# A change to a kernel

A Trainium2 kernel in raw Bass. Each change is traced through the code before it is run; then its result is given, and at the end why.

## The inputs

From the reference program:

~~~python
D_MODEL = 1024
BATCH = 1
SEQ = 256
DEPTH = 1
MLSTM_HEADS = 4
MLSTM_WIDTH = D_MODEL
MLSTM_HEAD_DIM = MLSTM_WIDTH // MLSTM_HEADS
MLSTM_CHUNK = 64
CONV_WIDTH = 4
ATTN_PATTERNS = ((128, 1), (512, 4), (2048, 16))
ATTN_GROUP_HEADS = 4
ATTN_HEAD_DIM = 128
ATTN_HEADS = ATTN_GROUP_HEADS * len(ATTN_PATTERNS)
ATTN_WIDTH = ATTN_HEADS * ATTN_HEAD_DIM
ATTN_OUT_WIDTH = ATTN_GROUP_HEADS * ATTN_HEAD_DIM
ATTN_BLOCK = 128
ALIBI_MAX_BIAS = 8.0
N_EXPERTS = 16
N_EXPERT_GROUPS = 4
EXPERTS_PER_GROUP = N_EXPERTS // N_EXPERT_GROUPS
TOP_K = 2
D_FF_EXPERT = 512
IN_SPLITS = (MLSTM_WIDTH, MLSTM_WIDTH, MLSTM_WIDTH, MLSTM_WIDTH, 2 * MLSTM_HEADS,
             ATTN_WIDTH, ATTN_WIDTH, ATTN_WIDTH, D_MODEL, D_MODEL)
IN_COLS = sum(IN_SPLITS)
EPS = 1e-6
kernel_name = "hybrid_mlstm_dilated_alibi_moe_block"
_drawn_inputs = setup_inputs
def setup_inputs(seed: int = 0) -> dict:
    key = jax.random.key(seed)
    ks = jax.random.split(key, 24)
    nrm = lambda k, shape, s: jax.random.normal(k, shape, jnp.float32) * s
    D, H = D_MODEL, MLSTM_HEADS
    i_b = nrm(ks[5], (DEPTH, H), 0.1)
    f_b = jnp.linspace(3.0, 6.0, H, dtype=jnp.float32)[None, :] + nrm(ks[6], (DEPTH, H), 0.1)
    return {
        "x": nrm(ks[0], (BATCH, SEQ, D), 1.0),
        "c": nrm(ks[1], (BATCH, D), 1.0),
        "ada_w": nrm(ks[2], (DEPTH, D, 6 * D), 0.5 * D ** -0.5),
        "ada_b": nrm(ks[3], (DEPTH, 6 * D), 0.02),
        "w_in": nrm(ks[4], (DEPTH, D, IN_COLS), D ** -0.5),
        "mlstm_conv": nrm(ks[7], (DEPTH, CONV_WIDTH, 2 * MLSTM_WIDTH), CONV_WIDTH ** -0.5),
        "mlstm_gate_b": jnp.concatenate([i_b, f_b], axis=-1),
        "mlstm_norm_g": 1.0 + nrm(ks[8], (DEPTH, MLSTM_WIDTH), 0.02),
        "w_branch_m": nrm(ks[9], (DEPTH, MLSTM_WIDTH, D), MLSTM_WIDTH ** -0.5),
        "w_branch_a": nrm(ks[10], (DEPTH, ATTN_OUT_WIDTH, D), ATTN_OUT_WIDTH ** -0.5),
        "w_out": nrm(ks[11], (DEPTH, D, D), D ** -0.5),
        "router_w": nrm(ks[12], (D, N_EXPERTS), D ** -0.5),
        "router_b": nrm(ks[13], (N_EXPERTS,), 0.01),
        "w_gate_e": nrm(ks[14], (DEPTH, N_EXPERTS, D, D_FF_EXPERT), D ** -0.5),
        "w_up_e": nrm(ks[15], (DEPTH, N_EXPERTS, D, D_FF_EXPERT), D ** -0.5),
        "w_down_e": nrm(ks[16], (DEPTH, N_EXPERTS, D_FF_EXPERT, D), D_FF_EXPERT ** -0.5),
        "norm_mix_g": 1.0 + nrm(ks[17], (DEPTH, D), 0.02),
        "norm_ffn_g": 1.0 + nrm(ks[18], (DEPTH, D), 0.02),
        "final_norm_g": 1.0 + nrm(ks[19], (D,), 0.02),
    }
def setup_inputs(seed=0):
    import zlib
    import numpy as np
    out = dict(_drawn_inputs(seed))
    spreads = {}
    factors = {'mlstm_norm_g': 8.0, 'norm_mix_g': 5.663, 'norm_ffn_g': 2.811, 'final_norm_g': 2.838}
    for name, (base, spread) in spreads.items():
        noise = np.random.default_rng([zlib.crc32(name.encode()), seed]).standard_normal(out[name].shape)
        drawn = base * np.exp(spread * noise) if base else spread * noise
        out[name] = __import__('jax').numpy.asarray(drawn.astype(out[name].dtype))
    for name, factor in factors.items():
        out[name] = (out[name] * factor).astype(out[name].dtype)
    return out
~~~

## The kernel

This version passes the check below. Parts that the changes do not touch are left out, as marked.

~~~python
import math
from contextlib import ExitStack
import concourse.bass as bass
from concourse import mybir
ALU = mybir.AluOpType
ACT = mybir.ActivationFunctionType
F32 = mybir.dt.float32
F32R = mybir.dt.float32r
I32 = mybir.dt.int32
AX_X = mybir.AxisListType.X
P = 128
D = 1024
KT = D // P
T = 256
TT = T // P
NB = 512
KB = 4
EPS = 1e-6
NEG = -1e30
MH, MD = 4, 256
AH, AD, AG = 12, 128, 3
AM = AH // AG
PATTERNS = ((128, 1), (512, 4), (2048, 16))
NE, FF = 16, 512
GROUPS, PER = 4, 4
SLOTS = 64
VISITS = T // SLOTS
RAW, RING = 4, 3
IF_AT = 4 * D
IF_N = 2 * MH
IN_GROUPS = (
# ... lines 32 to 40 left out
GROUP_LIST = IN_GROUPS + [("bm", 0, True), ("bm", NB, True), ("ba", 0, True), ("ba", NB, True),
                          ("wo", 0, False), ("wo", NB, False)]
EARLY = 3
BLOCKS = [(_g, _h * KB, _h == 0, _h == 1) for _h in range(2) for _g in range(EARLY)]
# ... lines 45 to 48 left out
LAST_BLOCK = {g: b for b, (g, _, _, end) in enumerate(BLOCKS) if end}
NBLK = len(BLOCKS)
BLK_IN = 2 * len(IN_GROUPS)
AHEAD = RING - 1
CONV_AT = {3: (0, 0), 4: (0, 1), 5: (1, 0), 6: (1, 1), 7: (2, 0), 8: (3, 0), 9: (3, 1), 10: (2, 1)}
WIF_AT = 6
GATES_AT, CUMSUM_AT, GATE_T_AT, GATE_BACK_AT = 9, 11, 12, 13
SCORE_M_AT = [14 + 2 * h for h in range(MH)]
VALUE_M_AT = [15 + 2 * h for h in range(MH)]
M_SCALE_AT = 22
MASKS_AT = 24
SCORE_A_AT = [28, 31, 34, 37]
TURN_A_AT = [30, 33, 36, 39]
VALUE_A_AT = [31, 34, 37, 40]
M_OUT_AT = 35
M_TURN_AT = [BLK_IN - 2, BLK_IN - 1]
FFN_COL_AT, SHIFT_LOGIT_AT = (42, 43), 44
BCAST_AT = {45: 0, 46: 3}
ADA_FIRST = 8
ADA_REST = 16
ADA_AT = {s: ADA_FIRST + i for i, s in enumerate([12, 13, 14, 15, 17, 18, 19, 21, 22, 23, 25, 26, 27, 30, 33, 36])}
FIRST = ([("ada", a) for a in range(4)] + [("w", 0), ("w", 1), ("ada", 4), ("ada", 5), ("w", 2), ("ada", 6), ("ada", 7),
                                           ("w", 3)])
STREAM = [item for item in FIRST if item[0] == "w"]
# ... lines 73 to 77 left out
POS = {item: n for n, item in enumerate(STREAM)}
QUADS = NE // 4
PAIRS = NE // 2
RSLOTS = 19
CHUNKS = 2 * PAIRS * 6
PARTS = [(matrix, half) for matrix in ("gate", "up", "down") for half in range(2)]
NPART = len(PARTS)
def build(nc, A, out):
    with ExitStack() as ctx:
        base = (nc.sbuf_base + 63) // 64 * 64
        ctx.enter_context(nc.sbuf_tensor("arena", [P, (nc.sbuf_usable_end - base) // 4 - 32], F32))
        K = 1024
        def at(name, kib, shape, dt=F32):
            return nc.alloc_sbuf_tensor_at(name, shape, dt, offset=base + int(kib * K))
        small_at = [192 * K]
        def small(name, shape, dt=F32):
            n = 4
            for s in shape[1:]:
                n *= s
            t = nc.alloc_sbuf_tensor_at(name, shape, dt, offset=base + small_at[0])
            small_at[0] += (n + 31) // 32 * 32
            assert base + small_at[0] <= nc.sbuf_usable_end - 256, (name, small_at[0])
            return t
        def sem(name):
            return ctx.enter_context(nc.semaphore(name))
# ... lines 103 to 132 left out
        ring = [at(f"ring{i}", k, [P, KB * FF]) for i, k in enumerate(
            [140, 148, 192, 96, 176, 80, 88] + last_raw[0:2] + [112, 104] + last_raw[2:4]
            + [32 + 8 * ((NBLK - 3) % RING), 56 + 8 * ((NBLK - 3) % RING), 32 + 8 * ((NBLK - 2) % RING),
               56 + 8 * ((NBLK - 2) % RING), 32 + 8 * ((NBLK - 1) % RING), 56 + 8 * ((NBLK - 1) % RING)])]
# ... lines 137 to 140 left out
        xg_hi = at("xg_hi", 120, [P, TT, D], F32R)
# ... lines 142 to 145 left out
        last_squares = at("last_squares", 138, [P, NB])
        y_hi_e = at("y_hi_e", 164, [P, D], F32R)
# ... lines 148 to 150 left out
        he_t = at("he_t", 172, [P, FF // P, 2 * SLOTS])
        scat = [at("scat0", 174, [P, T], F32R), at("scat1", 175, [P, T], F32R)]
        result = at("result", 120, [P, TT, D])
        fin_g = at("fin_g", 188, [P, D])
# ... lines 155 to 177 left out
        st = small("st", [P, 40])
# ... lines 179 to 191 left out
        many = small("many", [P, 2])
        many_i = small("many_i", [P, 2], I32)
        ps = [ctx.enter_context(nc.psum_tensor(f"ps{i}", [P, 512], F32)) for i in range(8)]
# ... lines 195 to 201 left out
        consts_ready, acc_zero = sem("consts_ready"), sem("acc_zero")
        pool_step, act_step, dve_step = sem("pool_step"), sem("act_step"), sem("dve_step")
        pe_side, act_side, dve_side = sem("pe_side"), sem("act_side"), sem("dve_side")
        qk_ready = sem("qk_ready")
        x_again, fin_loaded = sem("x_again"), sem("fin_loaded")
        ring_loaded = [sem(f"ring_loaded{i}") for i in range(RSLOTS)]
        chunk_used = sem("chunk_used")
        xg_split = sem("xg_split")
        onehot_ready, slots_turned, gathered, xe_act, xe_dve, scat_ready, scattered = (sem(n) for n in (
            "onehot_ready", "slots_turned", "gathered", "xe_act", "xe_dve", "scat_ready", "scattered"))
        sg_ready, he_ready, he_turned, he_t_ready, y_out, y_hi_ready, y_split = (sem(n) for n in (
            "sg_ready", "he_ready", "he_turned", "he_t_ready", "y_out", "y_hi_ready", "y_split"))
        moe_done, out_ready, stored = (sem(n) for n in ("moe_done", "out_ready", "stored"))
        order = {"pe": [], "act": [], "dve": []}
        def plan():
            pe, act, dve = order["pe"], order["act"], order["dve"]
            pe += ["vec_t", "x_t", "mod_col0"]
            act += ["c_silu", "x_ss", "x_sqrt", "x_norm", "x_up"] + [f"u_hi0_{k}" for k in range(KB)]
            dve += ["x_var", "x_rms", "vec", "chan0", "u_f32_0"] + [f"u_lo0_{k}" for k in range(KB)]
# ... lines 221 to 276 left out
                if s == LAST_BLOCK[25]:
                    dve += ["x1_0"]; act.append("x1_ss0")
                if s == LAST_BLOCK[25] + 1:
                    pe.append("x1_turn0"); act.append("x1_turned0")
            pe += ["wo_t0", "x1_turn1_t0", "x1_turn1_t1", "logits", "rank_sums"]
            act += ["x1_ss1_t0", "x1_turned1_t0", "x1_ss1_t1", "x1_turned1_t1", "x1_sqrt", "scores", "xg_hi0", "xg_hi1"]
            dve += ["x1_1_t0", "x1_1_t1", "x1_var", "x1_rms", "logits_all", "picked", "ranks", "many",
                    "x2_var0", "x2_var1"]
            act += ["x2_ss0", "x2_sqrt0", "x2_ss1", "x2_sqrt1"]
        plan()
        side_sem = {"pe": pe_side, "act": act_side, "dve": dve_side}
        where = {n: (e, i + 1) for e, names in order.items() for i, n in enumerate(names)}
        made = {"pe": 0, "act": 0, "dve": 0}
        def after(eng, *events):
            for e in events:
                engine, count = where[e]
                eng.wait_ge(side_sem[engine], count)
        def event(ins, name):
            engine, count = where[name]
            made[engine] += 1
            assert made[engine] == count, (name, made[engine], count)
            ins.then_inc(side_sem[engine], 1)
        def stepper(eng, s):
            count = [0]
            def step(ins):
                count[0] += 1
                ins.then_inc(s, 1)
                eng.wait_ge(s, count[0])
            return step
        conv_order = [g for g, half in CONV_AT.values() if half == 1]
        def evac_engine(g):
            return "dve" if GROUP_LIST[g][0] in ("qk", "bm", "ba", "wo") else "act"
        def banks_of(g):
            n = g if g < EARLY else (g - EARLY) % 2
            return 2 * n, 2 * n + 1
        def evacuated(eng, g):
            e = evac_engine(g)
            groups = [x for x in range(len(GROUP_LIST)) if evac_engine(x) == e]
            if e == "dve":
                groups = conv_order + groups[len(conv_order):]
            eng.wait_ge(evac_dve if e == "dve" else evac_act, groups.index(g) + 1)
        def raw_here(eng, item):
            n = POS[item]
            eng.wait_ge(raw_loaded[n % RAW], 16 * (n // RAW + 1))
            return raw[n % RAW]
        def used_up(eng, item):
            kind, n = item
            if kind == "w":
                eng.wait_ge(lo_ready, n + 1)
            else:
                eng.wait_ge(ada_done, n + 1)
        def block_source(item):
            kind, n = item
            if kind == "ada":
                h, k = (n - ADA_FIRST) // KT, (n - ADA_FIRST) % KT
                return A["ada_w"][0].rearrange("(p k) (a n) -> p k a n", k=KT, n=NB)[:, k, KB * (h + 1):KB * (h + 2), :]
            g, k0, _, _ = BLOCKS[n]
            name, c, _ = GROUP_LIST[g]
            w = {"bm": "w_branch_m", "ba": "w_branch_a", "wo": "w_out"}.get(name, "w_in")
            return A[w][0].rearrange("(k p) n -> p k n", p=P)[:, k0:k0 + KB, c:c + NB]
        def hm_bank(h, k):
            return ps[(0, 1, 4, 5)[2 * h + k // 2]][:, (k % 2) * T:(k % 2 + 1) * T]
# ... lines 339 to 341 left out
        def _(sp):
# ... lines 343 to 345 left out
            def load(slot, p, part, e):
                matrix, half = PARTS[part]
                w = matrices[matrix][(2 * p + e) % NE].rearrange("(k p) n -> p k n", p=P)
                k = w.shape[1] // 2
                sp.dma_start(ring[slot][:].rearrange("p (k n) -> p k n", k=k), w[:, half * k:(half + 1) * k, :]
                             ).then_inc(ring_loaded[slot], 16)
            def load_chunk(n):
                load(n % RSLOTS, n // (2 * NPART), n // 2 % NPART, n % 2)
# ... lines 354 to 394 left out
                    used_up(sp, ("w", NBLK - 13 + n))
                if n in (13, 15, 17):
                    sp.wait_ge(block_done, NBLK - 2 + (n - 13) // 2)
                load_chunk(n)
            after(sp, "logits")
            sp.dma_start(fin_g[:], A["final_norm_g"].rearrange("(a n) -> a n", a=1).broadcast_to([P, D])).then_inc(fin_loaded, 16)
            for n in range(RSLOTS, CHUNKS):
                sp.wait_ge(chunk_used, n - RSLOTS + 1)
                load_chunk(n)
            after(sp, "many")
            again = sp.value_load(many_i[0:1, 0:1], min_val=0, max_val=1)
            with sp.If(again == 1):
                with sp.Fori(0, VISITS - 1) as v:
                    for p in range(PAIRS):
                        sp.wait_ge(chunk_used, CHUNKS * v + (CHUNKS + 2 * p * NPART))
                        for part in range(NPART):
                            for e in range(2):
                                load(2 * part + e, p, part, e)
            for t in range(TT):
                for h in range(2):
                    sp.wait_ge(out_ready, 2 * t + h + 1)
                    sp.dma_start(out[0, t * P:(t + 1) * P, h * NB:(h + 1) * NB], result[:, t, h * NB:(h + 1) * NB]
                                 ).then_inc(stored, 16)
            sp.wait_ge(stored, 32 * TT)
        @block.gpsimd
        def _(pool):
            step = stepper(pool, pool_step)
            step(nc.gpsimd.memset(ones[:], 1.0))
            step(nc.gpsimd.memset(neg_tri[:], 0.0))
            nc.gpsimd.affine_select(out=ident[:], in_=neg_tri[:], compare_op=ALU.not_equal, fill=1.0, base=0,
                                    pattern=[[-1, P]], channel_multiplier=1).then_inc(consts_ready, 1)
            nc.gpsimd.affine_select(out=tri_le[:], in_=ones[:], compare_op=ALU.is_ge, fill=0.0, base=0,
                                    pattern=[[1, P]], channel_multiplier=-1).then_inc(consts_ready, 1)
            pool.wait_ge(consts_ready, 2)
            nc.gpsimd.affine_select(out=neg_tri[:], in_=neg_tri[:], compare_op=ALU.is_ge, fill=NEG, base=0,
                                    pattern=[[1, P]], channel_multiplier=-1).then_inc(consts_ready, 1)
            nc.gpsimd.iota(dist_i, pattern=[[-1, T]], base=P, channel_multiplier=1).then_inc(consts_ready, 1)
            nc.gpsimd.memset(mod[:], 0.0).then_inc(acc_zero, 1)
            after(pool, "a_prob3")
            nc.gpsimd.iota(slot_id, pattern=[[1, SLOTS]], base=0, channel_multiplier=0,
                           allow_small_or_imprecise_dtypes=True).then_inc(consts_ready, 1)
            nc.gpsimd.affine_select(out=tri_lt, in_=ones[:], compare_op=ALU.is_ge, fill=0.0, base=-1,
                                    pattern=[[1, P]], channel_multiplier=-1).then_inc(consts_ready, 1)
        @block.scalar
        def _(act):
            A_ = nc.scalar.activation
            step = stepper(act, act_step)
            def split_hi(b):
                src = raw_here(act, ("w", b))
                if b == 2:
                    act.wait_ge(ada_done, 5)
                if b >= RING:
                    act.wait_ge(block_done, b - RING + 1)
                nc.scalar.copy(hi[b % RING][:], src[:]).then_inc(hi_ready, 1)
# ... lines 449 to 473 left out
            def u_split_hi(j):
                after(act, "x_up", f"chan{j}")
                for k in range(KB * j, KB * (j + 1)):
                    ins = A_(u_hi[:, k, :], x_t[:, k, :], ACT.Identity, scale=chan[:, 2, k:k + 1], bias=chan[:, 0, k:k + 1])
                event(ins, f"u_hi{j}")
# ... lines 479 to 607 left out
            for t in range(TT):
                event(A_(xg_hi[:, t, :], x_res[:, t, :], ACT.Copy, scale=st[:, 14 + t:15 + t]), f"xg_hi{t}")
            def fill_xe(kb, cols, bank):
                for kk in (2 * kb, 2 * kb + 1):
                    ins = A_(xe_t[:, kk, 0:cols], ps[bank][:, (kk % 2) * T:(kk % 2) * T + cols], ACT.Identity,
                             scale=ffn_col[:, 1, kk:kk + 1], bias=ffn_col[:, 0, kk:kk + 1])
                ins.then_inc(xe_act, 1)
            def gate_silu(n):
                act.wait_ge(chunk_used, 2 * (n * NPART + 2))
                A_(sg[:], ps[4][:], ACT.Silu).then_inc(sg_ready, 1)
            def turn_out(n):
                act.wait_ge(he_turned, n + 1)
                nc.scalar.copy(he_t[:], ps[6][:].rearrange("p (k s) -> p k s", k=FF // P)).then_inc(he_t_ready, 1)
            def round_y(n):
                for h in range(2):
                    act.wait_ge(y_out, 2 * n + 1 + h)
                    nc.scalar.copy(y_hi_e[:, h * NB:(h + 1) * NB], y_e[:, h * NB:(h + 1) * NB]).then_inc(y_hi_ready, 1)
            for kb in (0, 2):
                act.wait_ge(gathered, kb + 1)
                fill_xe(kb, 4 * SLOTS, 4 + kb)
            for p in range(PAIRS):
                if p:
                    round_y(p - 1)
                gate_silu(p)
                turn_out(p)
                if p % 2 and p < PAIRS - 1:
                    for kb in (0, 2):
                        act.wait_ge(gathered, 4 * (p // 2 + 1) + kb + 1)
                        fill_xe(kb, 4 * SLOTS, 4)
            after(act, "many")
            again = act.value_load(many_i[0:1, 0:1], min_val=0, max_val=1)
            with act.If(again == 1):
                with act.Fori(0, (VISITS - 1) * PAIRS) as i:
                    for h in range(2):
                        act.wait_ge(y_out, 2 * i + (2 * PAIRS - 1 + h))
                        nc.scalar.copy(y_hi_e[:, h * NB:(h + 1) * NB], y_e[:, h * NB:(h + 1) * NB]).then_inc(y_hi_ready, 1)
                    for kb in (0, 2):
                        act.wait_ge(gathered, 4 * i + (4 * QUADS + kb + 1))
                        fill_xe(kb, 2 * SLOTS, 7)
                    act.wait_ge(chunk_used, 2 * NPART * i + (CHUNKS + 4))
                    A_(sg[:], ps[4][:], ACT.Silu).then_inc(sg_ready, 1)
                    act.wait_ge(he_turned, i + (PAIRS + 1))
                    nc.scalar.copy(he_t[:], ps[6][:].rearrange("p (k s) -> p k s", k=FF // P)).then_inc(he_t_ready, 1)
                round_y(VISITS * PAIRS - 1)
            with act.If(again == 0):
                round_y(PAIRS - 1)
            A_(st[:, 31:32], st[:, 2:3], ACT.Sqrt)
            for t in range(TT):
                for h in range(2):
                    act.wait_ge(moe_done, 2 * h + t + 1)
                    ins = A_(last_squares[:], ps[2 * t + h][:], ACT.Square, scale=1.0 / 32.0,
                             accum_out=st[:, 16 + 2 * t + h:17 + 2 * t + h])
                    if h == 0:
                        step(ins)
                event(ins, f"x2_ss{t}")
                after(act, f"x2_var{t}")
                event(A_(st[:, 32 + t:33 + t], st[:, 20 + t:21 + t], ACT.Sqrt), f"x2_sqrt{t}")
        @block.vector
        def _(dve):
            V = nc.vector
            step = stepper(dve, dve_step)
            ramp = rt[:, 15, 0, :]
            def split_lo(b):
                dve.wait_ge(hi_ready, b + 1)
                if b == 2:
                    dve.wait_ge(ada_done, 6)
                src = raw[POS[("w", b)] % RAW]
                V.tensor_tensor(lo[b % RING][:], src[:], hi[b % RING][:].bitcast(F32), ALU.subtract
                                ).then_inc(lo_ready, 1)
# ... lines 677 to 703 left out
            def inv_rms(ss, var, name):
                event(V.tensor_scalar(var, ss, 1.0 / D, EPS, ALU.mult, ALU.add), name)
# ... lines 706 to 709 left out
            after(dve, "c_silu")
            def modulate(j, bank):
                after(dve, "vec", f"mod_col{j}")
                half = slice(KB * j, KB * (j + 1))
                step(V.tensor_tensor(chan[:, 0:2, half], ps[bank][:, 0:2 * KT].rearrange("p (a k) -> p a k", a=2)[:, :, half],
                                     vec[:, 80:96].rearrange("p (a k) -> p a k", a=2)[:, :, half], ALU.add))
                event(V.scalar_tensor_tensor(out=chan[:, 2, half], in0=chan[:, 1, half], scalar=1.0,
                                             in1=vec[:, 64 + KB * j:68 + KB * j], op0=ALU.add, op1=ALU.mult), f"chan{j}")
                after(dve, "x_up", f"chan{j}")
                for k in range(KB * j, KB * (j + 1)):
                    ins = V.tensor_scalar(u_f32[:, k, :], x_t[:, k, :], chan[:, 2, k:k + 1], chan[:, 0, k:k + 1],
                                          ALU.mult, ALU.add)
                event(ins, f"u_f32_{j}")
            def split_first():
                after(dve, "u_f32_0")
                for k in range(KB):
                    after(dve, f"u_hi0_{k}")
                    event(V.tensor_tensor(u_lo[:, k, :], u_f32[:, k, :], u_hi[:, k, :].bitcast(F32), ALU.subtract), f"u_lo0_{k}")
            def u_split_lo(j):
                after(dve, f"u_f32_{j}", f"u_hi{j}")
                half = slice(KB * j, KB * (j + 1))
                event(V.tensor_tensor(u_lo[:, half, :], u_f32[:, half, :], u_hi[:, half, :].bitcast(F32), ALU.subtract),
                      f"u_lo{j}")
# ... lines 733 to 967 left out
            def one_hot_first(src3, best, key, dst3, width, pick=ALU.is_equal):
                step(V.tensor_reduce(best, src3, AX_X, ALU.max))
                for t in range(TT):
                    ins = V.scalar_tensor_tensor(out=key[:, t, :], in0=src3[:, t, :], scalar=best[:, t:t + 1],
                                                 in1=ramp[:, 0:width], op0=ALU.is_equal, op1=ALU.mult)
                step(ins)
                step(V.tensor_reduce(best, key, AX_X, ALU.max))
                step(V.tensor_tensor(dst3, key, best.unsqueeze(2).broadcast_to([P, TT, width]), pick))
# ... lines 976 to 987 left out
            event(V.tensor_tensor(rt[:, PICK], rt[:, OH1], rt[:, OH2], ALU.add), "picked")
# ... lines 989 to 1005 left out
            def build_onehot(q):
                for t in range(TT):
                    ins = V.tensor_tensor(
                        onehot[:, t, :].rearrange("p (e s) -> p e s", e=4),
                        slot_id.unsqueeze(1).broadcast_to([P, 4, SLOTS]),
                        slot_tab[:, t, 4 * q:4 * q + 4].unsqueeze(2).broadcast_to([P, 4, SLOTS]), ALU.is_equal)
                ins.then_inc(onehot_ready, 1)
            def fill_xe(kb, cols, bank):
                for kk in (2 * kb, 2 * kb + 1):
                    ins = V.tensor_scalar(xe_t[:, kk, 0:cols], ps[bank][:, (kk % 2) * T:(kk % 2) * T + cols],
                                          ffn_col[:, 1, kk:kk + 1], ffn_col[:, 0, kk:kk + 1], ALU.mult, ALU.add)
                ins.then_inc(xe_dve, 1)
            def gate_y():
                for h in range(2):
                    ins = V.tensor_tensor(y_e[:, h * NB:(h + 1) * NB], ps[6 + h][:], mod[:, 3, h * NB:(h + 1) * NB], ALU.mult)
                    ins.then_inc(y_out, 1)
            def split_y(h):
                cols = slice(h * NB, (h + 1) * NB)
                V.tensor_tensor(y_lo_e[:, cols], y_e[:, cols], y_hi_e[:, cols].bitcast(F32), ALU.subtract).then_inc(y_split, 1)
            def take_slots(side):
                V.tensor_copy(scat[side][:], ps[7][:, 0:T])
                for s in range(2):
                    rows_s = slice(64 * s, 64 * s + 64)
                    ins = V.tensor_copy(w_slot[rows_s, side:side + 1], ps[7][rows_s, T + s:T + s + 1])
                ins.then_inc(scat_ready, 1)
            def weigh(side):
                V.scalar_tensor_tensor(out=he[:], in0=ps[5][:], scalar=w_slot[:, side:side + 1], in1=sg[:],
                                       op0=ALU.mult, op1=ALU.mult).then_inc(he_ready, 1)
            dve.wait_ge(consts_ready, 6)
            build_onehot(0)
            for t in range(TT):
                after(dve, f"xg_hi{t}")
                V.scalar_tensor_tensor(out=xg_lo[:, t, :], in0=x_res[:, t, :], scalar=st[:, 14 + t:15 + t],
                                       in1=xg_hi[:, t, :].bitcast(F32), op0=ALU.mult, op1=ALU.subtract).then_inc(xg_split, 1)
            event(V.tensor_scalar(many_i[:, 0:1], many[:, 0:1], float(SLOTS), None, ALU.is_gt), "many")
            for kb in (1, 3):
                dve.wait_ge(gathered, kb + 1)
                fill_xe(kb, 4 * SLOTS, 4 + kb)
            for p in range(PAIRS):
                if p:
                    dve.wait_ge(chunk_used, 2 * p * NPART)
                    gate_y()
                    for h in range(2):
# ... lines 1049 to 1055 left out
                dve.wait_ge(sg_ready, p + 1)
                dve.wait_ge(chunk_used, 2 * (p * NPART + 4))
                weigh(p % 2)
                if p % 2 and p < PAIRS - 1:
                    for kb in (1, 3):
                        dve.wait_ge(gathered, 4 * (p // 2 + 1) + kb + 1)
                        fill_xe(kb, 4 * SLOTS, 5)
            dve.wait_ge(chunk_used, CHUNKS)
            gate_y()
            after(dve, "many")
            again = dve.value_load(many_i[0:1, 0:1], min_val=0, max_val=1)
            for h in range(2):
                dve.wait_ge(y_hi_ready, 2 * PAIRS - 1 + h)
                split_y(h)
            with dve.If(again == 1):
                with dve.Fori(0, (VISITS - 1) * PAIRS) as i:
                    V.tensor_copy(w_pair[:], comb_tab[:, :, bass.ds(2 * i + NE, 2)])
                    for t in range(TT):
                        for s in range(2):
# ... lines 1075 to 1080 left out
                    dve.wait_ge(scattered, i + 1)
                    dve.wait_ge(slots_turned, i + (PAIRS + 1))
                    take_slots(1)
                    dve.wait_ge(scat_ready, i + (PAIRS + 1))
                    dve.wait_ge(sg_ready, i + (PAIRS + 1))
                    dve.wait_ge(chunk_used, 2 * NPART * i + (CHUNKS + 8))
                    weigh(1)
                    dve.wait_ge(chunk_used, 2 * NPART * i + (CHUNKS + 2 * NPART))
                    gate_y()
                    for h in range(2):
                        dve.wait_ge(y_hi_ready, 2 * i + (2 * PAIRS + 1 + h))
                        split_y(h)
            dve.wait_ge(fin_loaded, 16)
            for t in range(TT):
                after(dve, f"x2_ss{t}")
                event(V.tensor_scalar(st[:, 20 + t:21 + t], st[:, 16 + 2 * t:17 + 2 * t], st[:, 17 + 2 * t:18 + 2 * t], EPS,
                                      ALU.add, ALU.add), f"x2_var{t}")
                after(dve, f"x2_sqrt{t}")
                step(V.reciprocal(st[:, 34 + t:35 + t], st[:, 32 + t:33 + t]))
                for h in range(2):
                    ins = V.scalar_tensor_tensor(out=result[:, t, h * NB:(h + 1) * NB], in0=ps[2 * t + h][:],
                                                 scalar=st[:, 34 + t:35 + t], in1=fin_g[:, h * NB:(h + 1) * NB],
                                                 op0=ALU.mult, op1=ALU.mult)
                    ins.then_inc(out_ready, 1)
        @block.tensor
        def _(pe):
            mm, tr = nc.tensor.matmul, nc.tensor.transpose
            pe.wait_ge(consts_ready, 2)
            def mod_columns(j, bank):
                pe.wait_ge(ada_done, 4 * (j + 1))
                for m in range(2):
                    for c in range(KB):
                        n = KT * m + KB * j + c
                        ins = mm(ps[bank][:, n:n + 1], acc_a[:, m, (KB * j + c) * P:(KB * j + c + 1) * P], ones[:, 0:1],
                                 start=(m == 0 and c == 0), stop=True, skip_group_check=True)
                event(ins, f"mod_col{j}")
# ... lines 1117 to 1127 left out
            def logits(t, h):
                for k in range(KB):
                    ins = mm(ps[4][:, t * NE:(t + 1) * NE], x_res_t[h][:, k, t * P:(t + 1) * P], rw_scaled[:, KB * h + k, :],
                             start=(t == 0 and h == 0 and k == 0), stop=(h == 1 and k == KB - 1), skip_group_check=True)
                return ins
# ... lines 1133 to 1325 left out
            def start_sums(t, h):
                mm(ps[2 * t + h][:], ident[:], x_res[:, t, h * NB:(h + 1) * NB], start=True, stop=False, skip_group_check=True)
            evacuated(pe, 26)
            for t in range(TT):
                for h in range(2):
                    start_sums(t, h)
            def keep_busy(n):
                for _ in range(n):
                    mm(ps[7][:], xg_hi[:, 0, 0:P], xg_hi[:, 0, 0:NB], start=True, stop=True)
            after(pe, "xg_hi0")
            keep_busy(8)
            after(pe, "logits_all", "picked")
            pe.wait_ge(consts_ready, 6)
            pick = rt[:, 9]
            mm(ps[4][:, 0:TT * NE], tri_lt, pick, start=True, stop=False, skip_group_check=True)
            mm(ps[4][:, NE:3 * NE], ones[:], pick[:, 0, :].unsqueeze(1).broadcast_to([P, TT, NE]), start=False, stop=False,
               skip_group_check=True)
            event(mm(ps[4][:, TT * NE:(TT + 1) * NE], ones[:], pick[:, 1, :], start=False, stop=True, skip_group_check=True),
                  "rank_sums")
            def gather_part(kb, cols, bank, parts=(0, 1)):
                for kk in (2 * kb, 2 * kb + 1):
                    dst = ps[bank][:, (kk % 2) * T:(kk % 2) * T + cols]
                    for part in parts:
                        x = (xg_hi, xg_lo)[part]
                        for t in range(TT):
                            ins = mm(dst, x[:, t, kk * P:(kk + 1) * P], onehot[:, t, 0:cols],
                                     start=(part == 0 and kk % 2 == 0 and t == 0), stop=(part == 1 and t == TT - 1),
                                     skip_group_check=True)
                if parts[-1] == 1:
                    ins.then_inc(gathered, 1)
            def gate_or_up(bank, half, slots, col):
                for k in range(KB):
                    kk = KB * half + k
                    for s in range(2):
                        w = ring[slots[s]][:].rearrange("p (k n) -> p k n", k=KB)
                        ins = mm(ps[bank][64 * s:64 * s + 64, :], xe_t[:, kk, col + s * SLOTS:col + (s + 1) * SLOTS], w[:, k, :],
                                 start=(kk == 0), stop=(kk == KT - 1))
                        if k == KB - 1:
                            ins.then_inc(chunk_used, 1)
            def down(half, slots):
                for h in range(2):
                    for k in range(2):
                        kk = 2 * half + k
                        for s in range(2):
                            w = ring[slots[s]][:].rearrange("p (k n) -> p k n", k=2)
                            ins = mm(ps[6 + h][64 * s:64 * s + 64, :], he_t[:, kk, s * SLOTS:(s + 1) * SLOTS],
                                     w[:, k, h * NB:(h + 1) * NB], start=(kk == 0), stop=(kk == FF // P - 1))
                            if k == 1 and h == 1:
                                ins.then_inc(chunk_used, 1)
            def turn_slots(col, weights):
                for t in range(TT):
                    tr(ps[7][:, t * P:(t + 1) * P], onehot[:, t, col:col + 2 * SLOTS].bitcast(F32), ident[:])
                for t in range(TT):
                    ins = mm(ps[7][:, T:T + 2], onehot[:, t, col:col + 2 * SLOTS].bitcast(F32), weights[:, t, :],
                             start=(t == 0), stop=(t == TT - 1))
                ins.then_inc(slots_turned, 1)
            def turn_he():
                for k in range(FF // P):
                    ins = tr(ps[6][:, k * P:(k + 1) * P], he[:, k * P:(k + 1) * P], ident[:])
                ins.then_inc(he_turned, 1)
            def scatter(side, t, halves=(0, 1)):
                for h in halves:
                    for y in (y_hi_e, y_lo_e):
                        ins = mm(ps[2 * t + h][:], scat[side][:, t * P:(t + 1) * P], y[:, h * NB:(h + 1) * NB],
                                 start=False, stop=False, skip_group_check=True)
                return ins
            def group_slots(g):
                slots = [(2 * g + e) % RSLOTS for e in range(2)]
                for e in range(2):
                    pe.wait_ge(ring_loaded[slots[e]], 16 * ((2 * g + e) // RSLOTS + 1))
                return slots
            keep_busy(3)
# ... lines 1398 to 1404 left out
            for p in range(PAIRS):
                col = (p % 2) * 2 * SLOTS
                for half in range(2):
                    if p % 2 == 0:
                        pe.wait_ge(xe_act, 2 * (p // 2) + (half + 1 if p == 0 else 2))
                        pe.wait_ge(xe_dve, 2 * (p // 2) + (half + 1 if p == 0 else 2))
                    else:
                        pe.wait_ge(sg_ready, p)
# ... lines 1413 to 1433 left out
                    pe.wait_ge(xe_act, 2 * q + 1)
                    gather_part(2, 4 * SLOTS, 4)
                    pe.wait_ge(xe_dve, 2 * q + 1)
                    gather_part(3, 4 * SLOTS, 5)
                pe.wait_ge(scat_ready, p + 1)
                pe.wait_ge(he_t_ready, p + 1)
                for half in range(2):
                    down(half, group_slots(p * NPART + 4 + half))
            after(pe, "many")
            again = pe.value_load(many_i[0:1, 0:1], min_val=0, max_val=1)
            with pe.If(again == 1):
                with pe.Fori(0, (VISITS - 1) * PAIRS) as i:
                    pe.wait_ge(y_split, 2 * i + 2 * PAIRS)
                    pe.wait_ge(scat_ready, i + PAIRS)
                    scatter(1, 0)
                    scatter(1, 1).then_inc(scattered, 1)
                    pe.wait_ge(onehot_ready, i + (QUADS + 1))
                    for kb in range(4):
                        if kb > 1:
                            pe.wait_ge(xe_act if kb == 2 else xe_dve, 2 * i + (2 * QUADS + 1))
                        gather_part(kb, 2 * SLOTS, 5 if kb % 2 else 7)
                    pe.wait_ge(xe_act, 2 * i + (2 * QUADS + 2))
                    pe.wait_ge(xe_dve, 2 * i + (2 * QUADS + 2))
                    for e in range(2 * NPART):
                        pe.wait_ge(ring_loaded[e], 16 * i + 16 * ((CHUNKS - 1 - e) // RSLOTS + 2))
                    for half in range(2):
                        gate_or_up(4, half, (2 * half, 2 * half + 1), 0)
                    turn_slots(0, w_pair)
                    for half in range(2):
                        gate_or_up(5, half, (4 + 2 * half, 5 + 2 * half), 0)
                    pe.wait_ge(he_ready, i + (PAIRS + 1))
                    turn_he()
                    pe.wait_ge(scat_ready, i + (PAIRS + 1))
                    pe.wait_ge(he_t_ready, i + (PAIRS + 1))
                    for half in range(2):
                        down(half, (8 + 2 * half, 9 + 2 * half))
                pe.wait_ge(y_split, 2 * VISITS * PAIRS)
            for h in range(2):
                pe.wait_ge(y_split, 2 * PAIRS - 1 + h)
                for t in range(TT):
                    scatter(1, t, (h,)).then_inc(moe_done, 1)
_INS = ["x", "c", "ada_w", "ada_b", "w_in", "mlstm_conv", "mlstm_gate_b", "mlstm_norm_g", "w_branch_m", "w_branch_a",
        "w_out", "router_w", "router_b", "w_gate_e", "w_up_e", "w_down_e", "norm_mix_g", "norm_ffn_g", "final_norm_g"]
_OUTS = [((1, 256, 1024), "float32")]
def kernel(**inputs):
    import numpy as _np
    import concourse.bacc as _bacc
    from concourse import mybir as _mybir
# ... lines 1482 to 1484 left out
    for name in _INS:
        a = _np.ascontiguousarray(inputs[name])
        arrays[f"in_{name}_dram"] = a
        aps[name] = nc.dram_tensor(f"in_{name}_dram", a.shape, _mybir.dt.from_np(a.dtype), kind="ExternalInput").ap()
    shape, dtype = _OUTS[0]
    out = nc.dram_tensor("out_0_dram", shape, _mybir.dt.from_np(_np.dtype(dtype)), kind="ExternalOutput").ap()
# ... lines 1491 to 1494 left out
~~~

## The check

Each version is built for the chip and then run in the instruction-level simulator with its race detector on. The run must end, and the outputs must be finite and agree with the reference within bounds. A version can fail by a data race, a semaphore race, a deadlock, NaN or inf, wrong values, a read of memory that it has not written, or a refusal by the build. The simulator fills memory that was never written with NaN and refuses most reads of bytes that still belong to an earlier tile.

## Change 1, to the kernel above

~~~diff
--- before.py
+++ after.py
@@ -205,13 +205,15 @@
         qk_ready = sem("qk_ready")
         x_again, fin_loaded = sem("x_again"), sem("fin_loaded")
         ring_loaded = [sem(f"ring_loaded{i}") for i in range(RSLOTS)]
+        last_loaded = [sem(f"last_loaded{e}") for e in range(2)]
         chunk_used = sem("chunk_used")
         xg_split = sem("xg_split")
         onehot_ready, slots_turned, gathered, xe_act, xe_dve, scat_ready, scattered = (sem(n) for n in (
             "onehot_ready", "slots_turned", "gathered", "xe_act", "xe_dve", "scat_ready", "scattered"))
         sg_ready, he_ready, he_turned, he_t_ready, y_out, y_hi_ready, y_split = (sem(n) for n in (
             "sg_ready", "he_ready", "he_turned", "he_t_ready", "y_out", "y_hi_ready", "y_split"))
-        moe_done, out_ready, stored = (sem(n) for n in ("moe_done", "out_ready", "stored"))
+        moe_done, squared, last_var, last_sqrt, last_rms, out_early, out_act, out_dve, stored = (sem(n) for n in (
+            "moe_done", "squared", "last_var", "last_sqrt", "last_rms", "out_early", "out_act", "out_dve", "stored"))
         order = {"pe": [], "act": [], "dve": []}
         def plan():
             pe, act, dve = order["pe"], order["act"], order["dve"]
@@ -280,9 +282,7 @@
                     pe.append("x1_turn0"); act.append("x1_turned0")
             pe += ["wo_t0", "x1_turn1_t0", "x1_turn1_t1", "logits", "rank_sums"]
             act += ["x1_ss1_t0", "x1_turned1_t0", "x1_ss1_t1", "x1_turned1_t1", "x1_sqrt", "scores", "xg_hi0", "xg_hi1"]
-            dve += ["x1_1_t0", "x1_1_t1", "x1_var", "x1_rms", "logits_all", "picked", "ranks", "many",
-                    "x2_var0", "x2_var1"]
-            act += ["x2_ss0", "x2_sqrt0", "x2_ss1", "x2_sqrt1"]
+            dve += ["x1_1_t0", "x1_1_t1", "x1_var", "x1_rms", "logits_all", "picked", "ranks", "many"]
         plan()
         side_sem = {"pe": pe_side, "act": act_side, "dve": dve_side}
         where = {n: (e, i + 1) for e, names in order.items() for i, n in enumerate(names)}
@@ -398,9 +398,25 @@
                 load_chunk(n)
             after(sp, "logits")
             sp.dma_start(fin_g[:], A["final_norm_g"].rearrange("(a n) -> a n", a=1).broadcast_to([P, D])).then_inc(fin_loaded, 16)
-            for n in range(RSLOTS, CHUNKS):
+            for n in range(RSLOTS, CHUNKS - 4):
                 sp.wait_ge(chunk_used, n - RSLOTS + 1)
                 load_chunk(n)
+            def load_columns(slot, e, h, q_of, done):
+                w = matrices["down"][NE - 2 + e].rearrange("(k p) n -> p k n", p=P)
+                for q in q_of:
+                    sp.dma_start(ring[slot][:].rearrange("p (k n) -> p k n", k=KB)[:, 2 * q:2 * q + 2, :],
+                                 w[:, 2 * q:2 * q + 2, h * NB:(h + 1) * NB]).then_inc(done, 16)
+            for e in range(2):
+                n = CHUNKS - 4 + e
+                sp.wait_ge(chunk_used, n - RSLOTS + 1)
+                w = matrices["down"][NE - 2 + e].rearrange("(k p) n -> p k n", p=P)
+                sp.dma_start(ring[n % RSLOTS][:].rearrange("p (k n) -> p k n", k=KB), w[:, :, 0:NB]
+                             ).then_inc(ring_loaded[n % RSLOTS], 16)
+            for q in range(2):
+                for e in range(2):
+                    n = CHUNKS - 2 + e
+                    sp.wait_ge(chunk_used, n - RSLOTS + 1)
+                    load_columns(n % RSLOTS, e, 1, (q,), last_loaded[e] if q else ring_loaded[n % RSLOTS])
             after(sp, "many")
             again = sp.value_load(many_i[0:1, 0:1], min_val=0, max_val=1)
             with sp.If(again == 1):
@@ -412,7 +428,7 @@
                                 load(2 * part + e, p, part, e)
             for t in range(TT):
                 for h in range(2):
-                    sp.wait_ge(out_ready, 2 * t + h + 1)
+                    sp.wait_ge(out_dve if h else out_act, t + 1)
                     sp.dma_start(out[0, t * P:(t + 1) * P, h * NB:(h + 1) * NB], result[:, t, h * NB:(h + 1) * NB]
                                  ).then_inc(stored, 16)
             sp.wait_ge(stored, 32 * TT)
@@ -622,6 +638,22 @@
                 for h in range(2):
                     act.wait_ge(y_out, 2 * n + 1 + h)
                     nc.scalar.copy(y_hi_e[:, h * NB:(h + 1) * NB], y_e[:, h * NB:(h + 1) * NB]).then_inc(y_hi_ready, 1)
+            def last_square(t, h):
+                act.wait_ge(moe_done, 2 * h + t + 1)
+                A_(last_squares[:], ps[2 * t + h][:], ACT.Square, scale=1.0 / 32.0,
+                   accum_out=st[:, 16 + 2 * t + h:17 + 2 * t + h]).then_inc(squared, 1)
+            def last_norm():
+                for n in range(2 * TT):
+                    if n:
+                        act.wait_ge(squared, n)
+                    last_square(n % TT, n // TT)
+                    if n >= TT:
+                        t = n - TT
+                        act.wait_ge(last_var, t + 1)
+                        A_(st[:, 32 + t:33 + t], st[:, 20 + t:21 + t], ACT.Sqrt).then_inc(last_sqrt, 1)
+                for t in range(TT):
+                    act.wait_ge(last_rms, t + 1)
+                    A_(result[:, t, 0:NB], result[:, t, 0:NB], ACT.Copy, scale=st[:, 34 + t:35 + t]).then_inc(out_act, 1)
             for kb in (0, 2):
                 act.wait_ge(gathered, kb + 1)
                 fill_xe(kb, 4 * SLOTS, 4 + kb)
@@ -649,19 +681,11 @@
                     act.wait_ge(he_turned, i + (PAIRS + 1))
                     nc.scalar.copy(he_t[:], ps[6][:].rearrange("p (k s) -> p k s", k=FF // P)).then_inc(he_t_ready, 1)
                 round_y(VISITS * PAIRS - 1)
+                last_norm()
             with act.If(again == 0):
+                A_(st[:, 31:32], st[:, 2:3], ACT.Sqrt)
                 round_y(PAIRS - 1)
-            A_(st[:, 31:32], st[:, 2:3], ACT.Sqrt)
-            for t in range(TT):
-                for h in range(2):
-                    act.wait_ge(moe_done, 2 * h + t + 1)
-                    ins = A_(last_squares[:], ps[2 * t + h][:], ACT.Square, scale=1.0 / 32.0,
-                             accum_out=st[:, 16 + 2 * t + h:17 + 2 * t + h])
-                    if h == 0:
-                        step(ins)
-                event(ins, f"x2_ss{t}")
-                after(act, f"x2_var{t}")
-                event(A_(st[:, 32 + t:33 + t], st[:, 20 + t:21 + t], ACT.Sqrt), f"x2_sqrt{t}")
+                last_norm()
         @block.vector
         def _(dve):
             V = nc.vector
@@ -1015,8 +1039,8 @@
                     ins = V.tensor_scalar(xe_t[:, kk, 0:cols], ps[bank][:, (kk % 2) * T:(kk % 2) * T + cols],
                                           ffn_col[:, 1, kk:kk + 1], ffn_col[:, 0, kk:kk + 1], ALU.mult, ALU.add)
                 ins.then_inc(xe_dve, 1)
-            def gate_y():
-                for h in range(2):
+            def gate_y(halves=(0, 1)):
+                for h in halves:
                     ins = V.tensor_tensor(y_e[:, h * NB:(h + 1) * NB], ps[6 + h][:], mod[:, 3, h * NB:(h + 1) * NB], ALU.mult)
                     ins.then_inc(y_out, 1)
             def split_y(h):
@@ -1060,11 +1084,11 @@
                     for kb in (1, 3):
                         dve.wait_ge(gathered, 4 * (p // 2 + 1) + kb + 1)
                         fill_xe(kb, 4 * SLOTS, 5)
-            dve.wait_ge(chunk_used, CHUNKS)
-            gate_y()
             after(dve, "many")
             again = dve.value_load(many_i[0:1, 0:1], min_val=0, max_val=1)
             for h in range(2):
+                dve.wait_ge(chunk_used, CHUNKS - 2 + 2 * h)
+                gate_y((h,))
                 dve.wait_ge(y_hi_ready, 2 * PAIRS - 1 + h)
                 split_y(h)
             with dve.If(again == 1):
@@ -1092,16 +1116,18 @@
                         split_y(h)
             dve.wait_ge(fin_loaded, 16)
             for t in range(TT):
-                after(dve, f"x2_ss{t}")
-                event(V.tensor_scalar(st[:, 20 + t:21 + t], st[:, 16 + 2 * t:17 + 2 * t], st[:, 17 + 2 * t:18 + 2 * t], EPS,
-                                      ALU.add, ALU.add), f"x2_var{t}")
-                after(dve, f"x2_sqrt{t}")
-                step(V.reciprocal(st[:, 34 + t:35 + t], st[:, 32 + t:33 + t]))
-                for h in range(2):
-                    ins = V.scalar_tensor_tensor(out=result[:, t, h * NB:(h + 1) * NB], in0=ps[2 * t + h][:],
-                                                 scalar=st[:, 34 + t:35 + t], in1=fin_g[:, h * NB:(h + 1) * NB],
-                                                 op0=ALU.mult, op1=ALU.mult)
-                    ins.then_inc(out_ready, 1)
+                dve.wait_ge(squared, t + 1)
+                V.tensor_tensor(result[:, t, 0:NB], ps[2 * t][:], fin_g[:, 0:NB], ALU.mult).then_inc(out_early, 1)
+            for t in range(TT):
+                dve.wait_ge(squared, TT + t + 1)
+                V.tensor_scalar(st[:, 20 + t:21 + t], st[:, 16 + 2 * t:17 + 2 * t], st[:, 17 + 2 * t:18 + 2 * t], EPS,
+                                ALU.add, ALU.add).then_inc(last_var, 1)
+                dve.wait_ge(last_sqrt, t + 1)
+                dve.wait_ge(out_early, TT)
+                V.reciprocal(st[:, 34 + t:35 + t], st[:, 32 + t:33 + t]).then_inc(last_rms, 1)
+                dve.wait_ge(last_rms, t + 1)
+                V.scalar_tensor_tensor(out=result[:, t, NB:D], in0=ps[2 * t + 1][:], scalar=st[:, 34 + t:35 + t],
+                                       in1=fin_g[:, NB:D], op0=ALU.mult, op1=ALU.mult).then_inc(out_dve, 1)
         @block.tensor
         def _(pe):
             mm, tr = nc.tensor.matmul, nc.tensor.transpose
@@ -1372,6 +1398,14 @@
                                      w[:, k, h * NB:(h + 1) * NB], start=(kk == 0), stop=(kk == FF // P - 1))
                             if k == 1 and h == 1:
                                 ins.then_inc(chunk_used, 1)
+            def last_down(h, kk_of, slots):
+                for kk in kk_of:
+                    for s in range(2):
+                        w = ring[slots[s]][:].rearrange("p (k n) -> p k n", k=KB)
+                        ins = mm(ps[6 + h][64 * s:64 * s + 64, :], he_t[:, kk, s * SLOTS:(s + 1) * SLOTS], w[:, kk, :],
+                                 start=(kk == 0), stop=(kk == KB - 1))
+                        if kk == KB - 1:
+                            ins.then_inc(chunk_used, 1)
             def turn_slots(col, weights):
                 for t in range(TT):
                     tr(ps[7][:, t * P:(t + 1) * P], onehot[:, t, col:col + 2 * SLOTS].bitcast(F32), ident[:])
@@ -1437,8 +1471,16 @@
                     gather_part(3, 4 * SLOTS, 5)
                 pe.wait_ge(scat_ready, p + 1)
                 pe.wait_ge(he_t_ready, p + 1)
-                for half in range(2):
-                    down(half, group_slots(p * NPART + 4 + half))
+                if p < PAIRS - 1:
+                    for half in range(2):
+                        down(half, group_slots(p * NPART + 4 + half))
+                else:
+                    last_down(0, range(KB), group_slots(p * NPART + 4))
+                    slots = group_slots(p * NPART + 5)
+                    last_down(1, (0, 1), slots)
+                    for e in range(2):
+                        pe.wait_ge(last_loaded[e], 16)
+                    last_down(1, (2, 3), slots)
             after(pe, "many")
             again = pe.value_load(many_i[0:1, 0:1], min_val=0, max_val=1)
             with pe.If(again == 1):
@@ -1472,6 +1514,9 @@
                 pe.wait_ge(y_split, 2 * PAIRS - 1 + h)
                 for t in range(TT):
                     scatter(1, t, (h,)).then_inc(moe_done, 1)
+                if h == 0:
+                    for _ in range(4):
+                        mm(ps[4][:], scat[1][:, 0:P], y_hi_e[:, 0:NB], start=True, stop=True)
 _INS = ["x", "c", "ada_w", "ada_b", "w_in", "mlstm_conv", "mlstm_gate_b", "mlstm_norm_g", "w_branch_m", "w_branch_a",
         "w_out", "router_w", "router_b", "w_gate_e", "w_up_e", "w_down_e", "norm_mix_g", "norm_ffn_g", "final_norm_g"]
 _OUTS = [((1, 256, 1024), "float32")]
~~~

### Trace

1. Hunks in order.
- Semaphores: adds `last_loaded[0..1]`, `squared`, `last_var`, `last_sqrt`, `last_rms`, `out_early`, `out_act`, `out_dve`; drops `out_ready`.
- Plan: the `x2_*` events leave the ends of the `dve` and `act` lists.
- SP: chunks 92 to 95 become column halves of the down matrices in slots 16, 17, 18, 0; the second pair of chunks is cut in two DMAs each.
- SP stores: wait on `out_act`/`out_dve`.
- ScalarE: `last_square`, `last_norm`, called in both branches; the dummy `Sqrt` moves into the `again == 0` branch.
- VectorE: `gate_y(halves)`; the last gate is split by half; the tail is rewritten over `result`, `st`, banks 0 to 3.
- TensorE: `last_down` for pair 7 on banks 6 and 7; four filler matmuls into bank 4.

2. Semaphore count and plan. The net growth is eight semaphores; the printed ones plus the hidden ones would have to approach the 256 on the core that the Trainium skill's overview gives, of which some are reserved, and the printed names do not come near it. `event` asserts `made[engine] == count`; the removed names stood at the end of both lists, so no earlier index moves, and every printed `x2_*` use goes with them. The plan is partly left out, but the tail entries are printed.

3. Ring counts. CHUNKS = 96, RSLOTS = 19. `range(19, 92)` loads up to chunk 91. Chunk 92 is slot 16, its fifth load (16, 35, 54, 73, 92); `group_slots(46)` waits 16*(92//19+1) = 80. Chunk 93 is slot 17, also 80. Chunk 94 is slot 18 (18, 37, 56, 75, 94), wait 80. Chunk 95 is slot 0 (0, 19, 38, 57, 76, 95), wait 96. Each slot still gets exactly one +16 on `ring_loaded`, because q=1 goes to `last_loaded[e] if q`. Could a q=1 completion fill a q=0 wait? No, they are distinct semaphores, each with one DMA in flight.

4. Reuse of the slots. `sp.wait_ge(chunk_used, n - RSLOTS + 1)`: n=92 waits 74, n=95 waits 77, that is, chunk 76 in slot 0 used. Both q passes repeat the wait. The multi-visit loop waits for `ring_loaded[0]` at 16*(95//19+2) = 112, the seventh load, still right; its first overwrite waits `chunk_used` 96, which comes only after the q=1 bytes were read.

5. Shapes. `w` is [128, 4, 1024]; `w[:, :, 0:NB]` is [128, 4, 512] against the ring view with k=4 of 2048 elements: equal. `load_columns` moves [128, 2, 512] on both sides. Experts are 14+e, as `(2*p+e) % NE` gives for p=7. `last_down(0)` takes `w[:, kk, :]`, 512 wide, columns 0:512, to `ps[6]`; `last_down(1)` columns 512:1024 to `ps[7]`. Rows kk 0,1 wait `ring_loaded`, rows 2,3 wait `last_loaded[e] >= 16`. The product is the same.

6. `chunk_used` total. At p=7 it enters at 92. `last_down(0)` increments at kk=3 for s=0,1: 94. `last_down(1, (0, 1))` adds nothing; `(2, 3)` adds two: 96. Start flags: kk==0 for rows 0:64 and 64:128; the PSUM page of the Trainium skill makes the cleared bits per bank and quadrant, so the two groups do not clear each other. The partial stop between (0,1) and (2,3) leaves the accumulation open in bank 7, and nothing writes that bank in between.

7. Is bank 6 or 7 read while TensorE writes it? VectorE waits `CHUNKS - 2 + 2 * h`: 94, then reads `ps[6]` while TensorE fills `ps[7]`, a different bank. At 96 it reads `ps[7]`. In the multi-visit branch TensorE next writes `ps[7]` in `gather_part`, after `y_split` 16, which follows `gate_y((1,))`. Before `last_down`, the waits on `scat_ready` 8 and `he_t_ready` 8 free both banks.

8. Earlier overwriting of `y_e`, `y_hi_e`, `y_lo_e`. Half 0 of pair 7 is now written at `chunk_used` 94 rather than 96. The scatter of pair 6 reads these buffers. Its call is in left-out lines inside the p loop, ahead of the printed down code, and the TensorE page says matmuls complete in program order; the increment to 94 is later. `y_hi_ready` 15 is met by ScalarE after `y_out` 15, the same count in `round_y(7)` (2*7+1+0). Then `gate_y((1,))` writes `y_e[:, 512:]`, disjoint from half 0. No circular wait: ScalarE needs only `y_out`, `many` and its own earlier work.

9. ScalarE tail by hand. n=0: `moe_done` 1, square of bank 0, `squared` 1. n=1: `squared` 1, `moe_done` 2, bank 2. n=2: `squared` 2, `moe_done` 3, bank 1; then `last_var` 1, `Sqrt`, `last_sqrt` 1. n=3: `squared` 3, `moe_done` 4, bank 3; `last_var` 2, `last_sqrt` 2. The write-after-write on `last_squares` is closed by `act.wait_ge(squared, n)`. Only one branch runs, so the absolute counts hold in both; in the multi-visit case the dummy `Sqrt` is merely absent.

10. VectorE tail against it. At `squared` 1 it reads bank 0 while ScalarE is on bank 2; at `squared` 2 it reads bank 2 while ScalarE is on bank 1. At `squared` 3 it computes `st[:, 20]` from `st[:, 16:18]`, written by n=0 and n=2. After `last_sqrt` 1 it takes the reciprocal, waits its own `last_rms` 1, and reads bank 1 while ScalarE may read bank 3. For t=1 it waits `squared` 4 before bank 3. TensorE meanwhile writes banks 1 and 3 only before `moe_done` 3 and 4. No pair meets in a bank.

11. Does ScalarE see the early product in `result[:, t, 0:NB]`? The `dve.wait_ge(out_early, TT)` precedes the reciprocal, whose completion gives `last_rms`; ScalarE waits `last_rms` t+1. So the write is complete transitively. `ACT.Copy` with a per-partition scale is the form of `xg_hi`, and the in-place operand matches element for element. The value is x·g·rms, the same quantity as before.

12. Aliasing: `result` and `xg_hi` both sit at 120 KiB with 8 KiB. The early write comes after `squared` 1, hence after `moe_done` 1, after every `gather_part` and `keep_busy` printed. The fillers read `scat[1]` and `y_hi_e[:, 0:NB]`, not `xg_hi`. `fin_g` is covered by `fin_loaded` 16.

13. Fillers: bank 4 was last read by `gate_silu`; `sg_ready` leads to `weigh`, `he_ready`, and the TensorE wait before `turn_he`. Both operands are F32R; the output is 512 fp32, one bank. ScalarE rounds only `y_hi_e[:, 512:]` at that time, so the read columns are stable.

14. Stores: h=0 waits `out_act` t+1, h=1 waits `out_dve` t+1; both reach 2, and `stored` reaches 64. VectorE operands have one PSUM input each, legal.

15. Weighing: no count, bank or buffer was found out of order. The riskiest access is VectorE's early write into `result` over `xg_hi`, closed by `act.wait_ge(moe_done, ...)` ahead of `squared`; next is the earlier rewriting of `y_hi_e`, whose last reader is in left-out lines but bounded by the position of `last_down`. The forecast is a pass.

Verdict before the run: it passes the check (chance of passing: 88 in 100).

### Result

The version passed the check. It also gave the right result on a Trainium2 chip.

## Why change 1 passed

A near version failed with a data race:

~~~text
PsumBankConflict: PSUM bank conflict (core 0): DVE READ(ps0) and the earlier Activation READ(ps0) both use PSUM bank 0, partitions 0-31, and nothing orders them: the earlier instruction is Activation instruction #268 and engine DVE is only synchronized with Activation instructions through #267.
Prior Instruction I-1245 : ACT Activation wait:S[moe_done]>=1 out=[dt.float32@last_squares_121_set:[[512, 128], [1, 512]], dt.float32@st_146_set+16:[[40, 128], [1, 1]]] in=[dt.float32@ps0_set:[[512, 128], [1, 512]], 0, 0.03125, 0] func=ActivationFunctionType.Square  update:S[act_step]++1
[cut]
~~~

From that version to this one (the hunks that bear on the fault; 4 others are left out):

~~~diff
--- before.py
+++ after.py
@@ -213,5 +213,6 @@
         sg_ready, he_ready, he_turned, he_t_ready, y_out, y_hi_ready, y_split = (sem(n) for n in (
             "sg_ready", "he_ready", "he_turned", "he_t_ready", "y_out", "y_hi_ready", "y_split"))
-        moe_done, out_act, out_dve, stored = (sem(n) for n in ("moe_done", "out_act", "out_dve", "stored"))
+        moe_done, squared, last_var, last_sqrt, last_rms, out_early, out_act, out_dve, stored = (sem(n) for n in (
+            "moe_done", "squared", "last_var", "last_sqrt", "last_rms", "out_early", "out_act", "out_dve", "stored"))
         order = {"pe": [], "act": [], "dve": []}
         def plan():
@@ -640,4 +639,20 @@
                     act.wait_ge(y_out, 2 * n + 1 + h)
                     nc.scalar.copy(y_hi_e[:, h * NB:(h + 1) * NB], y_e[:, h * NB:(h + 1) * NB]).then_inc(y_hi_ready, 1)
+            def last_square(t, h):
+                act.wait_ge(moe_done, 2 * h + t + 1)
+                A_(last_squares[:], ps[2 * t + h][:], ACT.Square, scale=1.0 / 32.0,
+                   accum_out=st[:, 16 + 2 * t + h:17 + 2 * t + h]).then_inc(squared, 1)
+            def last_norm():
+                for n in range(2 * TT):
+                    if n:
+                        act.wait_ge(squared, n)
+                    last_square(n % TT, n // TT)
+                    if n >= TT:
+                        t = n - TT
+                        act.wait_ge(last_var, t + 1)
+                        A_(st[:, 32 + t:33 + t], st[:, 20 + t:21 + t], ACT.Sqrt).then_inc(last_sqrt, 1)
+                for t in range(TT):
+                    act.wait_ge(last_rms, t + 1)
+                    A_(result[:, t, 0:NB], result[:, t, 0:NB], ACT.Copy, scale=st[:, 34 + t:35 + t]).then_inc(out_act, 1)
             for kb in (0, 2):
                 act.wait_ge(gathered, kb + 1)
@@ -668,19 +682,9 @@
                     nc.scalar.copy(he_t[:], ps[6][:].rearrange("p (k s) -> p k s", k=FF // P)).then_inc(he_t_ready, 1)
                 round_y(VISITS * PAIRS - 1)
+                last_norm()
             with act.If(again == 0):
+                A_(st[:, 31:32], st[:, 2:3], ACT.Sqrt)
                 round_y(PAIRS - 1)
-            for t in range(TT):
-                for h in range(2):
-                    act.wait_ge(moe_done, 2 * h + t + 1)
-                    ins = A_(last_squares[:], ps[2 * t + h][:], ACT.Square, scale=1.0 / 32.0,
-                             accum_out=st[:, 16 + 2 * t + h:17 + 2 * t + h])
-                    if h == 0:
-                        step(ins)
-                event(ins, f"x2_ss{t}")
-                after(act, f"x2_var{t}")
-                event(A_(st[:, 32 + t:33 + t], st[:, 20 + t:21 + t], ACT.Sqrt), f"x2_sqrt{t}")
-            for t in range(TT):
-                after(act, f"x2_g{t}", f"x2_rms{t}")
-                A_(result[:, t, 0:NB], result[:, t, 0:NB], ACT.Copy, scale=st[:, 34 + t:35 + t]).then_inc(out_act, 1)
+                last_norm()
         @block.vector
         def _(dve):
@@ -1113,13 +1117,14 @@
             dve.wait_ge(fin_loaded, 16)
             for t in range(TT):
-                dve.wait_ge(moe_done, t + 1)
-                event(V.tensor_tensor(result[:, t, 0:NB], ps[2 * t][:], fin_g[:, 0:NB], ALU.mult), f"x2_g{t}")
+                dve.wait_ge(squared, t + 1)
+                V.tensor_tensor(result[:, t, 0:NB], ps[2 * t][:], fin_g[:, 0:NB], ALU.mult).then_inc(out_early, 1)
             for t in range(TT):
-                after(dve, f"x2_ss{t}")
-                event(V.tensor_scalar(st[:, 20 + t:21 + t], st[:, 16 + 2 * t:17 + 2 * t], st[:, 17 + 2 * t:18 + 2 * t], EPS,
-                                      ALU.add, ALU.add), f"x2_var{t}")
-                after(dve, f"x2_sqrt{t}")
-                event(V.reciprocal(st[:, 34 + t:35 + t], st[:, 32 + t:33 + t]), f"x2_rms{t}")
-                after(dve, f"x2_rms{t}")
+                dve.wait_ge(squared, TT + t + 1)
+                V.tensor_scalar(st[:, 20 + t:21 + t], st[:, 16 + 2 * t:17 + 2 * t], st[:, 17 + 2 * t:18 + 2 * t], EPS,
+                                ALU.add, ALU.add).then_inc(last_var, 1)
+                dve.wait_ge(last_sqrt, t + 1)
+                dve.wait_ge(out_early, TT)
+                V.reciprocal(st[:, 34 + t:35 + t], st[:, 32 + t:33 + t]).then_inc(last_rms, 1)
+                dve.wait_ge(last_rms, t + 1)
                 V.scalar_tensor_tensor(out=result[:, t, NB:D], in0=ps[2 * t + 1][:], scalar=st[:, 34 + t:35 + t],
                                        in1=fin_g[:, NB:D], op0=ALU.mult, op1=ALU.mult).then_inc(out_dve, 1)
~~~

The tail could most easily have broken where ScalarE and VectorE both read banks 0 and 2: `last_square` squares `ps[2 * t + h]`, and VectorE multiplies `ps[2 * t]` by `fin_g`. `dve.wait_ge(squared, t + 1)` keeps them apart, because `squared` is incremented by the Square itself. VectorE reads bank 0 after Square n=0 and bank 2 after n=1, while ScalarE has moved to banks 2 and 1. For h=1, `dve.wait_ge(squared, TT + t + 1)` does the same for banks 1 and 3.

The near version had `dve.wait_ge(moe_done, t + 1)`. `moe_done` only shows that TensorE has finished, and ScalarE waited for the same value. The message names this pair: I-1245, waiting `S[moe_done]>=1` and reading `ps0`, against a DVE read of `ps0`, with VectorE synchronized only through #267 and the earlier instruction #268.

The deciding rule comes from the message and agrees with the skill's PSUM page: two engines on one bank and quadrant need an order even when both only read. By that page the near version would raise `PSUM_COLLISION` on a chip wherever the two reads overlap in time (not run). In the kernel before the change, `after(dve, f"x2_ss{t}")` stood before every VectorE read of these banks in the tail.

The trace in hindsight. The forecast was right. Step 10 decided it, with step 9's order of squares: bank by bank it sets VectorE behind `squared`.

Step 6 is false in "At p=7 it enters at 92": `chunk_used` is 84 when pair 7 starts and 92 only when `last_down` starts. This does not change a conclusion.

Step 15 ranked the write over `xg_hi` above the bank reads, where the near version failed.

Step 8 rested on left-out lines for pair 6's scatter, as did step 13 for the wait before `turn_he` in the pair loop, and step 2 for the semaphore total. The pass settles these for the simulated run.

To carry over. When a tail is reordered so that VectorE and ScalarE both read the same PSUM banks, check that the second reader is ordered behind the first, for instance by a wait on a semaphore incremented by the first reader's instruction, since the matmul's completion semaphore releases both readers at once.
